# A change to a kernel

A Trainium2 kernel in Tile. Each change is traced through the code before it is run; then its result is given, and at the end why.

## The inputs

From the reference program:

~~~python
D_MODEL = 1024
BATCH = 1
SEQ = 2048
DEPTH = 1
HEAD_DIM = 64
CONV_WIDTH = D_MODEL // 2
CONV_GROUPS = CONV_WIDTH // HEAD_DIM
CONV_K = 3
LRU_WIDTH = D_MODEL
LRU_HEADS = LRU_WIDTH // HEAD_DIM
LRU_CONV_K = 4
LRU_C = 8.0
MIX_WIDTH = CONV_WIDTH + LRU_WIDTH
IN_COLS = 3 * CONV_WIDTH + 2 * LRU_WIDTH
D_FF = 4 * D_MODEL
EPS = 1e-6
kernel_name = "hymba_style_shortconv_rglru_block"
_drawn_inputs = setup_inputs
def setup_inputs(seed: int = 0) -> dict:
    key = jax.random.key(seed)
    ks = jax.random.split(key, 20)
    L = DEPTH
    nrm = jax.random.normal
    x = nrm(ks[0], (BATCH, SEQ, D_MODEL), jnp.float32)
    norm_mix_g = 1.0 + 0.02 * nrm(ks[1], (L, D_MODEL), jnp.float32)
    w_in = nrm(ks[2], (L, D_MODEL, IN_COLS), jnp.float32) * D_MODEL ** -0.5
    conv_w = nrm(ks[3], (L, CONV_K, CONV_WIDTH), jnp.float32) * CONV_K ** -0.5
    rnn_conv_w = nrm(ks[4], (L, LRU_CONV_K, LRU_WIDTH), jnp.float32) * LRU_CONV_K ** -0.5
    rnn_conv_b = 0.01 * nrm(ks[5], (L, LRU_WIDTH), jnp.float32)
    w_a = nrm(ks[6], (L, LRU_HEADS, HEAD_DIM, HEAD_DIM), jnp.float32) * HEAD_DIM ** -0.5
    b_a = 0.01 * nrm(ks[7], (L, LRU_WIDTH), jnp.float32)
    w_x = nrm(ks[8], (L, LRU_HEADS, HEAD_DIM, HEAD_DIM), jnp.float32) * HEAD_DIM ** -0.5
    b_x = 0.01 * nrm(ks[9], (L, LRU_WIDTH), jnp.float32)
    a_c = jax.random.uniform(ks[10], (L, LRU_WIDTH), jnp.float32, 0.9, 0.999)
    s = a_c ** (1.0 / LRU_C)
    lru_lambda = jnp.log(s) - jnp.log1p(-s)
    g_norm_conv = 1.0 + 0.02 * nrm(ks[11], (L, CONV_WIDTH), jnp.float32)
    g_norm_rnn = 1.0 + 0.02 * nrm(ks[12], (L, LRU_WIDTH), jnp.float32)
    w_out = nrm(ks[13], (L, MIX_WIDTH, D_MODEL), jnp.float32) * MIX_WIDTH ** -0.5
    norm_mlp_g = 1.0 + 0.02 * nrm(ks[14], (L, D_MODEL), jnp.float32)
    w_mlp_in = nrm(ks[15], (L, D_MODEL, D_FF), jnp.float32) * D_MODEL ** -0.5
    w_mlp_out = nrm(ks[16], (L, D_FF, D_MODEL), jnp.float32) * D_FF ** -0.5
    final_norm_g = 1.0 + 0.02 * nrm(ks[17], (D_MODEL,), jnp.float32)
    return {"x": x, "norm_mix_g": norm_mix_g, "w_in": w_in, "conv_w": conv_w,
            "rnn_conv_w": rnn_conv_w, "rnn_conv_b": rnn_conv_b,
            "w_a": w_a, "b_a": b_a, "w_x": w_x, "b_x": b_x,
            "lru_lambda": lru_lambda, "g_norm_conv": g_norm_conv,
            "g_norm_rnn": g_norm_rnn, "w_out": w_out, "norm_mlp_g": norm_mlp_g,
            "w_mlp_in": w_mlp_in, "w_mlp_out": w_mlp_out,
            "final_norm_g": final_norm_g}
def setup_inputs(seed=0):
    import zlib
    import numpy as np
    out = dict(_drawn_inputs(seed))
    spreads = {}
    factors = {'b_a': 28.086,
     'b_x': 21.869,
     'g_norm_conv': 82.129,
     'g_norm_rnn': 62.939,
     'norm_mlp_g': 13.776,
     'final_norm_g': 23.358}
    for name, (base, spread) in spreads.items():
        noise = np.random.default_rng([zlib.crc32(name.encode()), seed]).standard_normal(out[name].shape)
        drawn = base * np.exp(spread * noise) if base else spread * noise
        out[name] = __import__('jax').numpy.asarray(drawn.astype(out[name].dtype))
    for name, factor in factors.items():
        out[name] = (out[name] * factor).astype(out[name].dtype)
    return out
~~~

## The kernel

This version passes the check below. Parts that the changes do not touch are left out, as marked.

~~~python
# ... lines 1 to 5 stand in the diff
from concourse._compat import with_exitstack
from concourse.masks import make_identity
F32 = mybir.dt.float32
F32R = mybir.dt.float32r
AF = mybir.ActivationFunctionType
ALU = mybir.AluOpType
MUL, ADD, SUB, MAX = ALU.mult, ALU.add, ALU.subtract, ALU.max
P = 128
SEQ = 2048
D = 1024
KD = D // P
TB = 512
NB = SEQ // TB
NT = TB // P
NLRU = 8
NCONV = 4
COL_B, COL_C, COL_V, COL_X, COL_G = 0, 512, 1024, 1536, 2560
DFF = 4096
NS = DFF // 512
EPS = 1e-6
TSLOTS = 27
WSLOTS = 15
WARM = 6
AHEAD = 2
OUT_AHEAD = 2
LEAD1 = 2
SUMS1 = 4
LEAD2 = 2
IN_AHEAD = 3
SOONER = 200
PERIOD = 4
BG_FROM = 14
BG_UNITS = 24
BG_STEPS = 2
ORDER = (1, 2, 6, 5, 7, 3, 4)
# ... lines 41 to 55 left out
def block_kernel(
# ... lines 57 to 59 left out
    w_in,
    w_out,
# ... lines 62 to 69 left out
):
    nc = tc.nc
    V = nc.vector
    x = x[0]
    w_in = w_in[0]
    w_out = w_out[0]
# ... lines 76 to 79 left out
    hp = ctx.enter_context(tc.tile_pool(name="hp", bufs=2))
    tp = ctx.enter_context(tc.tile_pool(name="tp", bufs=TSLOTS))
    wp = ctx.enter_context(tc.tile_pool(name="wp", bufs=WSLOTS))
    xp = ctx.enter_context(tc.tile_pool(name="xp", bufs=3))
    sp = ctx.enter_context(tc.tile_pool(name="sp", bufs=4))
    rp = ctx.enter_context(tc.tile_pool(name="rp", bufs=1))
    dp = ctx.enter_context(
        tc.tile_pool(name="dp", bufs=2, space=bass.MemoryType.DRAM)
    )
    psp = ctx.enter_context(
        tc.tile_pool(name="psp", bufs=4, space=bass.MemoryType.PSUM)
    )
    elsewhere = set()
    def temp(name, shape=(P, 2, TB), dt=F32):
        if name in elsewhere:
            return wp.tile(list(shape), dt, tag="w", name=name)
        return tp.tile(list(shape), dt, tag="t", name=name)
    def wtile(name, shape, dt=F32):
        return wp.tile(list(shape), dt, tag="w", name=name)
    def psum(name, shape=(P, 2, TB)):
        return psp.tile(list(shape), F32, tag="ps", name=name)
    def wide(name, extra):
        return xp.tile([P, 2, TB + extra], F32, tag="x", name=name)
    def small(name):
        return sp.tile([P, NT], F32, tag=name, name=name)
    def src_col(w, col):
        v = w[:, col : col + 256].rearrange("(k p) c -> p k c", p=P)
        return [v[:, 0:4, :], v[:, 4:8, :]], (P, 4, 256)
# ... lines 108 to 116 left out
    PAIRED = 2
    UNITS = ("x0", "g0", "x1", "c0", "g1", "x2", "v0", "g2", "x3", "b0", "g3", "c1", "v1", "b1")
    COLS = dict(x=COL_X, g=COL_G, c=COL_C, v=COL_V, b=COL_B)
    for b in range(PAIRED):
        for nm in UNITS:
            units.append((nm, src_col(w_in, COLS[nm[0]] + 256 * int(nm[1]))))
        for pr in range(4):
            units.append(("oB%d" % pr, src_row(w_out, 512 + 256 * pr)))
        for pr in range(2):
            units.append(("oA%d" % pr, src_row(w_out, 256 * pr)))
# ... lines 127 to 130 left out
    def put_by(u, tiles):
        cache[units[u][0]] = []
        for part in tiles:
            row = []
            for t in part:
                d = dp.tile(list(t.shape), F32, name="d_w")
                nc.sync.dma_start(d, t.bitcast(F32))
                row.append(d)
            cache[units[u][0]].append(row)
    def is_kept(u):
        return units[u][0] in cache
    cursor = [0]
    def load_tiles(srcs, shape, name, new):
        tiles = []
        for s in srcs:
            r = new(name, shape)
            nc.sync.dma_start(r, s)
            tiles.append(r)
        return tiles
    def split_into(hi, lo, src, lo_engine=None):
        nc.scalar.copy(hi, src)
        return (lo_engine or V).tensor_tensor(lo, src, hi.bitcast(F32), SUB).ins
    def load_unit(u):
# ... lines 154 to 160 left out
        for hi_d, lo_d in zip(*cache[units[u][0]]):
            for to, d, nm in ((his, hi_d, "w_hi"), (los, lo_d, "w_lo")):
                t = wtile(nm, shape, F32R)
                made_at["sp"] = nc.sync.dma_start(t.bitcast(F32), d).ins
                to.append(t)
        splits[u] = (his, los)
    def split_unit(u, lo_engine=None):
# ... lines 168 to 174 left out
        for r in raws.pop(u):
            hi = wtile("w_hi", shape, F32R)
            lo = wtile("w_lo", shape, F32R)
            split_into(hi, lo, r, lo_engine)
            his.append(hi)
            los.append(lo)
        splits[u] = (his, los)
    def take(nm, ahead=AHEAD, lo_engine=None):
        u = cursor[0]
        assert units[u][0] == nm, (units[u][0], nm)
        cursor[0] += 1
        for v in range(u + 1, u + ahead + 1):
            load_unit(v)
        if ahead and not (u + ahead + 1 < len(units) and is_kept(u + ahead + 1)):
            load_unit(u + ahead + 1)
        for v in range(u + 1, u + ahead + 1):
            split_unit(v, lo_engine)
        if KEEP(u, NU):
            put_by(u, splits[u])
        return splits.pop(u)
    def passes(s, m):
        return [(s[0], m[0]), (s[0], m[1]), (s[1], m[0])]
    def mm_cols(ps, w, h, j, lo=0, hi=TB, ks=range(KD)):
        for k in ks:
            pl = passes(w, h)
            for i, (ws, hs) in enumerate(pl):
                nc.tensor.matmul(
                    ps[:, j, lo:hi],
                    ws[k // 4][:, k % 4, j * P : (j + 1) * P],
                    hs[:, k, lo:hi],
                    start=k == 0 and i == 0,
                    stop=k == KD - 1 and i == len(pl) - 1,
                )
    made = {}
    def col_unit(nm, h, ahead=AHEAD):
        if nm in made:
            return made.pop(nm)
        w = take(nm, ahead)
        if BG_UNITS <= cursor[0] < BG_UNITS + 9:
            for _ in range(BG_STEPS):
                step()
        ps = psum("ps_" + nm[0])
        for ks in (range(4), range(4, KD)):
            for j in range(2):
                mm_cols(ps, w, h, j, ks=ks)
        return ps
    def mm_rows(ps, y, w, j, t, first, final):
        pl = passes(y, w)
        for i, (ys, ws) in enumerate(pl):
            for half in range(2):
                nc.tensor.matmul(
                    ps[:, half, :],
                    ys[:, j, t * P : (t + 1) * P],
                    ws[j][:, 0, half * 512 : (half + 1) * 512],
                    start=first and i == 0,
                    stop=final and i == len(pl) - 1,
                )
    ident = cp.tile([P, P], F32, name="ident")
    make_identity(nc, ident)
    ones_raw = temp("ones_raw", (P, P))
    nc.gpsimd.memset(ones_raw, 1.0)
    ones_r = cp.tile([P, P], F32R, name="ones_r")
    nc.scalar.copy(ones_r, ones_raw)
    ones = ones_r.bitcast(F32)
    xt = {}
    xtt = {}
    def load_x(b, ths=(0, 1)):
        for th in ths:
            for dh in range(2):
                r = temp("x")
                r0 = b * TB + th * 256
                nc.sync.dma_start(
# ... lines 247 to 252 left out
    def load_xt(b, qs=range(4)):
        for q in qs:
            r = temp("xT")
            nc.sync.dma_start(
                r,
                x_t[q * 256 : q * 256 + 256, b * TB : b * TB + TB].rearrange(
# ... lines 259 to 264 left out
    def gain(src):
        g = temp("gain", (P, D))
        nc.sync.dma_start(g, src[None, :].broadcast_to([P, D]))
# ... lines 268 to 273 left out
    def split_gates(r):
        hi = temp("gate_hi", (P, NLRU, P), F32R)
        lo = temp("gate_lo", (P, NLRU, P), F32R)
        split_into(hi, lo, r)
        gates[:] = hi, lo, 0
    gates_kept = []
    def keep_gates():
        for t in gates[:2]:
            d = dp.tile([P, NLRU, P], F32, name="d_gate")
            nc.sync.dma_start(d, t.bitcast(F32))
            gates_kept.append(d)
# ... lines 285 to 293 left out
    nrows = sum(n for _, n in ROWS)
    prm = cp.tile([P, nrows], F32, name="prm")
    nc.sync.dma_start(prm, rows_t)
    for q in range(4):
        r = temp("xT")
        for i in range(2):
            k0 = 256 * q + 128 * i
            nc.sync.dma_start(r[:, i, :], x_t[k0 : k0 + P, 0:TB])
        xtt[0, q] = r
        if q % 2 == 0:
            raws.setdefault(0, []).append(wtile("raw", units[0][1][1]))
# ... lines 305 to 315 left out
    for nm, n in ROWS:
# ... lines 317 to 361 left out
        hi = temp("diag_hi", (P, n, P), F32R)
# ... lines 363 to 369 left out
        hi = temp("diag_hi", (P, n, P), F32R)
# ... lines 371 to 389 left out
    def new_h():
        return (
            hp.tile([P, KD, TB], F32R, tag="h", name="h_hi"),
            hp.tile([P, KD, TB], F32R, tag="h", name="h_lo"),
# ... lines 394 to 409 left out
    ):
        h = new_h()
        for _ in range(WARM):
            nc.tensor.matmul(start_x[:, 0, :P], ones_raw, ones_raw, start=True, stop=True)
        for _ in range(WARM):
            nc.tensor.matmul(start_x[:, 0, :P], ones_raw, ones_raw, start=True, stop=True)
        his = [wtile("w_hi", units[0][1][1], F32R) for _ in range(2)]
        los = [wtile("w_lo", units[0][1][1], F32R) for _ in range(2)]
# ... lines 418 to 449 left out
        raws.pop(0)
        cursor[0] = 1
# ... lines 452 to 511 left out
        hi = temp("y_hi", dt=F32R)
# ... lines 513 to 528 left out
    def stats(acc, n, nm, ps=None):
# ... lines 530 to 544 left out
    def lru_take(pr, psx, row=None):
# ... lines 546 to 552 left out
        nc.gpsimd.tensor_copy(halo[:, c0 : c0 + 2, :], xr_in[:, :, TB : TB + 3])
        return xr_in
    def lru_conv(pr, xr_in):
        c0 = 2 * pr
        xr = temp("xr")
        for j in range(2):
            c = c0 + j
            V.tensor_scalar(
                xr[:, j, :],
                xr_in[:, j, 0:TB],
# ... lines 563 to 567 left out
            for k in range(1, 4):
                V.scalar_tensor_tensor(
                    xr[:, j, :],
                    xr_in[:, j, k : k + TB],
# ... lines 572 to 577 left out
    def lru_split(xr):
        xr_hl = (temp("xr_hi", dt=F32R), temp("xr_lo", dt=F32R))
        made_at["xr_lo"] = split_into(*xr_hl, xr)
        return xr_hl
    def lru_gelu(pr, h, row=None):
# ... lines 583 to 620 left out
    def lru_scan(pr, st, acc):
# ... lines 622 to 633 left out
        nc.gpsimd.tensor_copy(state[:, c0 : c0 + 2, :], v[:, :, TB - 1 : TB])
# ... lines 635 to 646 left out
    def conv_v(pr, h, gc, row=None):
# ... lines 648 to 652 left out
        nc.gpsimd.tensor_copy(haloc[:, c0 : c0 + 2, :], cv[:, :, TB : TB + 2])
# ... lines 654 to 656 left out
        return u, cv[:, :, 0:TB]
    def conv_taps(c0, cv):
        u = temp("u")
        for j in range(2):
            c = c0 + j
            V.tensor_scalar(u[:, j, :], cv[:, j, 0:TB], par("conv_w", c), None, MUL)
            for k in range(1, 3):
                V.scalar_tensor_tensor(
                    u[:, j, :],
                    cv[:, j, k : k + TB],
# ... lines 667 to 677 left out
    def spill(nm, t):
        d = dp.tile(list(t.shape), F32, name="d_" + nm)
# ... lines 680 to 685 left out
    def split_new(src, new, nm, lo_engine=None):
        shape = list(src.shape)
        hi = new(nm + "_hi", shape, F32R)
        lo = new(nm + "_lo", shape, F32R)
        made_at["split"] = split_into(hi, lo, src, lo_engine)
        return hi, lo
    class Up:
# ... lines 693 to 697 left out
        def load(self, fs=range(2)):
            v = w1[:, 512 * self.s : 512 * self.s + 512].rearrange(
                "(h k p) (f c) -> f h p k c", p=P, h=2, f=2
            )
            for f in fs:
                pair = []
                for h in range(2):
                    r = wtile("w1", (P, 4, 256))
                    nc.sync.dma_start(r, v[f, h])
                    pair.append(r)
                if f == 0:
                    self.a11, self.a12 = pair
                else:
                    self.a21, self.a22 = pair
        def sums(self, i):
            tt = V.tensor_tensor
            if i == 6:
                self.s3 = wtile("s3", (P, 4, 256))
                tt(self.s3, self.a11, self.a21, SUB)
                tt(self.a21, self.a21, self.a22, ADD)
                self.s2 = self.a11
                tt(self.s2, self.a21, self.a11, SUB)
            if i == 3:
                tt(self.a12, self.a12, self.s2, SUB)
        def prepare(self, i):
            src = {1: "a11", 2: "a12", 6: "s2", 5: "a21", 7: "s3", 3: "a12", 4: "a22"}[i]
            self.ready[i] = split_new(getattr(self, src), wtile, "w")
        def multiply(self, i, H):
            w = self.ready.pop(i)
# ... lines 727 to 750 left out
        def drain(self, i, Z):
# ... lines 752 to 763 left out
            tt = V.tensor_tensor
# ... lines 765 to 778 left out
            elif i == 3:
                V.tensor_add(self.c12, self.w, self.c12)
                square(self.c12)
                s3 = temp("z3")
                tt(s3, self.c11, self.c12, SUB)
                keep(7, s3)
                tt(self.c12, self.c12, self.c22, ADD)
                keep(5, self.c12)
                self.z2 = temp("z2")
                tt(self.z2, self.c12, self.c11, SUB)
                keep(6, self.z2)
            elif i == 4:
# ... lines 791 to 795 left out
                tt(z4, c21, self.z2, SUB)
                keep(3, z4)
    class Down:
# ... lines 799 to 804 left out
        def load(self, a, home=None):
            r0 = 1024 * self.s + 512 * a
            v = w2[r0 : r0 + 512, :].rearrange(
                "(f j p) (e n) -> f e p j n", p=P, f=2, e=2
            )
            order = ((11, (0, 0)), (21, (1, 0)), (12, (0, 1)), (22, (1, 1)))
            for n, (nm, (f, e)) in enumerate(order):
                t = temp("w2") if home is None else home[:, n]
                nc.sync.dma_start(t, v[f, e])
                self.b[a, nm] = t
        def fetch(self, i, a, Z):
            self.z[i, a] = refill("z", Z[2 * self.s + a, i])
        def sums(self, a):
            tt = V.tensor_tensor
            b11, b12, b21, b22 = (self.b[a, n] for n in (11, 12, 21, 22))
            t3 = temp("t3")
            tt(t3, b22, b12, SUB)
            tt(b12, b12, b11, SUB)
            t2 = temp("t2")
            tt(t2, b22, b12, SUB)
            self.t.update({(1, a): b11, (2, a): b21, (3, a): b22, (5, a): b12, (6, a): t2, (7, a): t3})
# ... lines 826 to 828 left out
        def prepare(self, i, a):
            z = split_new(self.z.pop((i, a)), wtile, "z")
            self.ready[i, a] = (z, split_new(self.t[i, a] if (i, a) in self.t else self.b[a, {1: 11, 2: 21}[i]], wtile, "w"))
        def multiply(self, i, a):
            z, w = self.ready.pop((i, a))
            if a == 0 and i in (1, 2, 5):
                ps = [psum("dn") for _ in range(2)]
# ... lines 836 to 855 left out
        def multiply_last(self, after):
            pl = []
            for a in range(2):
                z, w = self.ready.pop((4, a))
                pl.append(passes(z, w))
# ... lines 861 to 891 left out
    class Finish:
# ... lines 893 to 913 left out
        def factors(self, t0, n):
            dh = 1 - self.dh
            tt = slice(t0, t0 + n)
# ... lines 917 to 919 left out
            rs = self.rs[:, tt]
            if n == 1:
                V.scalar_tensor_tensor(
                    a, self.ss[dh][:, tt], 1.0 / D, self.ss[self.dh][:, tt], MUL, ADD
                )
            else:
                V.tensor_scalar(a, self.ss[dh][:, tt], 1.0 / D, None, MUL)
                V.tensor_add(a, a, self.ss[self.dh][:, tt])
# ... lines 928 to 936 left out
        def rows(self, t0, n):
            dh = 1 - self.dh
            for t in range(t0, t0 + n):
                rs = self.rs[:, t : t + 1]
                r0 = self.b * TB + t * P
# ... lines 942 to 947 left out
        def tiles(self, other):
# ... lines 949 to 952 left out
            def take_tile(t, ps):
# ... lines 954 to 958 left out
                if held:
                    end(held.pop())
                held.append(t)
                if t == NT - 1:
                    end(held.pop())
            return take_tile
    bcs = [cp.tile([P, TB], F32, name="bcs%d" % i) for i in range(2)]
    factors = {}
    nxt = {}
    def next_part(b, n, ps=None):
# ... lines 969 to 971 left out
        if n < 4:
            th, dh = n // 2, n % 2
            r = temp("xq")
            r0 = b * TB + th * 256
# ... lines 976 to 996 left out
    def next_split(b, q, lo_engine=None):
        ks = slice(2 * q, 2 * q + 2)
        split_into(nxt["h"][0][:, ks], nxt["h"][1][:, ks], xtt[b, q], lo_engine)
    def mixers(b, h, early=None):
        def part(n):
            next_part(b + 1, n)
            if b + 1 == PAIRED:
# ... lines 1004 to 1006 left out
        row = row2 = None
        if b == 0:
            row, row2 = (row0[:, j : j + 1, :].broadcast_to([P, 2, TB]) for j in range(2))
# ... lines 1010 to 1033 left out
        xr = lru_conv(2, x_in)
        ysB[1], accB = lru_scan(1, st, accB)
        xs = lru_split(xr)
        gs = lru_gelu(2, h, row)
        x_in = lru_take(3, col_unit("x3", h), row)
        part(4)
        ysA[0], accA = conv_b(0, h, accA, u)
        st = lru_gates(2, xr, xs, gs)
        xr = lru_conv(3, x_in)
        ysB[2], accB = lru_scan(2, st, accB)
        xs = lru_split(xr)
        gs = lru_gelu(3, h, row)
        gc = conv_c(1, h, row2)
        st = lru_gates(3, xr, xs, gs)
        ysB[3], accB = lru_scan(3, st, accB)
        fold(accB)
        part(6)
        load_x(b)
        yB = split_y(ysB[0], "g_norm_rnn", 0)
        u = conv_v(1, h, gc, row)
        y1 = split_y(ysB[1], "g_norm_rnn", 2)
        ysA[1], accA = conv_b(1, h, accA, u)
        return ysA, [yB, y1] + ysB[2:], accA, accB
    def conv_stats(acc):
        fold(acc)
        return stats(acc, 512, "A")
    HALVES = {
        "x0": ("x0", "x1"), "x1": ("x2", "x3"), "g0": ("g0", "g1"), "g1": ("g2", "g3"),
        "c": ("c0", "c1"), "v": ("v0", "v1"), "b": ("b0", "b1"),
    }
# ... lines 1064 to 1159 stand in the diff
    class In(Up):
        def load(self, i):
            if (self.s, i) in sums_of:
                ds = sums_of[self.s, i]
            else:
                f, k = {1: (0, 0), 2: (0, 1), 4: (1, 1)}[i]
                ds = [part[k] for part in cache[HALVES[self.s][f]]]
            row = []
            for d, nm in zip(ds, ("w_hi", "w_lo")):
                t = wtile(nm, (P, 4, 256), F32R)
                nc.sync.dma_start(t.bitcast(F32), d)
                row.append(t)
            self.ready[i] = tuple(row)
    LAST = (6, 7, 4, 5, 3)
    def mixers2(b, H, rest, st):
        elsewhere.update(("xr", "xr_hi", "xr_lo", "r", "gi", "gc", "bq"))
        ins = {nm: In(nm) for nm in PORDER}
        seq = [(nm, i) for nm in PORDER[:2] for i in ORDER[:2]]
        seq += [(nm, i) for nm in PORDER[:2] for i in ORDER[2:]]
        seq += [(nm, i) for nm in PORDER[2:-2] for i in ORDER]
        seq += [(nm, i) for nm in PORDER[-2:] for i in ORDER[:2]]
        seq += [(nm, i) for i in LAST for nm in PORDER[-2:]]
        x_in, v_of, s_of, gc, us = {}, {}, {}, {}, {}
        accA, accB = [], []
        yA = [[None] * 2 for _ in range(2)]
        yB = [[None] * 4 for _ in range(2)]
        st.update(accA=accA, accB=accB, yA=yA, yB=yB)
        stt, ts, tt = V.scalar_tensor_tensor, V.tensor_scalar, V.tensor_tensor
        todo = {}
        def at(n, fn, *args):
            todo.setdefault(min(n, len(seq) - 1), []).append((fn, *args))
        def square(y, q):
            return nc.scalar.activation(q, y, AF.Square).ins
        def add_rows(acc, n, q):
            if not acc:
                acc.append(temp("acc"))
                acc.append([False] * 2)
# ... lines 1197 to 1203 left out
        def spill_y(y):
            d = dp.tile(list(y.shape), F32, name="d_y")
            nc.scalar.dma_start(d, y)
            return d
        class Chain:
            def __init__(self, pr, n):
                self.key, self.c0 = (pr, n), 2 * pr
            def conv(self, j):
                src = x_in[self.key] if j == 0 else x_in.pop(self.key)
# ... lines 1213 to 1216 left out
                ts(o, src[:, j, 0:TB], par("rnn_conv_w", c), par("rnn_conv_b", c), MUL, ADD)
                for k in range(1, 4):
                    stt(o, src[:, j, k : k + TB], par("rnn_conv_w", 8 * k + c), o, MUL, ADD)
            def split(self):
                self.hl = lru_split(self.xr)
# ... lines 1222 to 1261 left out
            def scan(self):
# ... lines 1263 to 1269 left out
                nc.gpsimd.tensor_copy(state[:, c0 : c0 + 2, :], v[:, :, TB - 1 : TB])
                v_of[self.key] = v
            def times(self):
                s, v = s_of[self.key], v_of[self.key]
                V.tensor_mul(s, v, s)
            def out(self):
                pr, n = self.key
                s, v = s_of.pop(self.key), v_of[self.key]
# ... lines 1278 to 1283 left out
            def add(self):
                add_rows(accB, self.key[1], v_of.pop(self.key))
        chains = [Chain(m // 2, m % 2) for m in range(8)]
        for at_n in range(PERIOD, PERIOD * 11):
            m, phase = divmod(at_n, PERIOD)
            def put(m, name, *args):
                if 0 <= m < len(chains):
                    at(at_n, getattr(chains[m], name), *args)
            if phase == 0:
                put(m - 3, "times")
                put(m - 2, "gates", 0)
                put(m - 3, "out")
            elif phase == 1:
                put(m - 3, "add")
                put(m - 2, "gates", 1)
                put(m - 2, "tanh")
            elif phase == 2:
                put(m - 2, "decay")
            else:
                put(m - 1, "split")
                put(m - 2, "scan")
# ... lines 1305 to 1311 left out
        def gelu(key):
            nc.scalar.activation(s_of[key], s_of[key], AF.Gelu_apprx_tanh)
        for n, key in ((4, (0, 0)), (14, (0, 1)), (14, (1, 1)), (27, (2, 0)), (30, (2, 1)), (30, (3, 1))):
            at(n, gelu, key)
        def with_halo(t, hal, c0, n):
            m = hal.shape[2]
            nc.gpsimd.tensor_copy(t[:, :, 0:m], hal[:, c0 : c0 + 2, :])
            nc.gpsimd.tensor_copy(hal[:, c0 : c0 + 2, :], t[:, :, TB : TB + m])
# ... lines 1320 to 1336 left out
        def complete(at_n, kind, k, f, n, t, ps):
# ... lines 1338 to 1341 left out
            if kind == "x":
# ... lines 1343 to 1345 left out
                for key in keys:
                    with_halo(x_in[key], halo, 2 * pr, n)
# ... lines 1348 to 1354 left out
            elif kind == "v":
                g = gc.pop((pr, n))
# ... lines 1357 to 1361 left out
                for key in keys:
                    cv = x_in.pop(key)
                    with_halo(cv, haloc, 2 * pr, n)
                    def taps(key=key, cv=cv):
                        us[key] = conv_taps(2 * pr, cv)
                    todo.setdefault(at_n, []).append((taps,))
            else:
                u = us.pop((pr, n))
# ... lines 1370 to 1376 left out
                todo.setdefault(at_n + 1, []).append((add_rows, accA, n, t))
# ... lines 1378 to 1392 left out
        for n in range(-IN_AHEAD, len(seq)):
            m = n + IN_AHEAD
            if m < len(seq):
                ins[seq[m][0]].load(seq[m][1])
            if n < 0:
                continue
            nm, i = seq[n]
# ... lines 1400 to 1403 left out
            for fn, *args in todo.pop(n, ()):
                fn(*args)
            rest(n)
            for fn, *args in todo.pop(n, ()):
                fn(*args)
        for fn, *args in todo.pop(len(seq)):
            fn(*args)
    def w_out_rows(b, ysB, accB, during):
        po = [psum("po") for _ in range(NT)]
        held = []
        for pr in range(4):
# ... lines 1415 to 1420 left out
            for t in range(NT):
                if pr < 2 and t == 3:
                    held.append((y, w))
# ... lines 1424 to 1426 left out
            if pr == 0 and b + 1 == PAIRED:
                next_part(b + 2, 8, po[3][:, 1, :])
            if pr == 1:
                if b + 1 <= PAIRED:
                    next_part(b + 1, 8, po[3][:, 0, :])
                rB = stats(accB, D, "B", po[3][:, 1, 0:NT])
# ... lines 1433 to 1442 left out
            ps = psum("tps", (P, KD, P))
        for k in range(KD):
            nc.tensor.transpose(ps[:, k, :], xs[:, k // 4, k % 4 * P : (k % 4 + 1) * P], ident)
        for q in range(4):
            nc.scalar.copy(r[q][:, :, t * P : (t + 1) * P], ps[:, 2 * q : 2 * q + 2, :])
    def w_out_conv(b, ysA, rA, ahead, after, held=1, between=None):
        gmlp = gain(norm_mlp_g[0])
        ws = [take("oA0", ahead=ahead), take("oA1", ahead=0)]
        ys = [
            y if isinstance(y, tuple) else split_y(y, "g_norm_conv", 2 * pr)
            for pr, y in enumerate(ysA)
        ]
        xs = []
        for t in range(NT):
            po = psum("po")
            for pr in range(2):
                for j in range(2):
                    mm_rows(po, ys[pr], ws[pr], j, t, pr == 0 and j == 0, pr == 1 and j == 1)
            if between and t == 1:
                between()
            for dh in range(2):
                xv = x_half(b, t, dh)
                V.scalar_tensor_tensor(xv, po[:, dh], rA[:, t : t + 1], xv, MUL, ADD)
            n_xs, root = norm_tile(b, t, gmlp)
            xs.append(n_xs)
            if t % 2:
                for dh in range(2):
                    keep_x[b, t // 2, dh] = spill("x2", xt[b, t // 2, dh])
            if t and t - 1 < NT - held:
# ... lines 1472 to 1478 stand in the diff
    hs = {}
    def operand(i, tiles):
        H[i] = tuple((lambda k, n=n: tiles[n][k // 2][:, k % 2, :]) for n in range(2))
        return tiles
    def new_operand(i):
        return operand(i, [[temp("H%d" % i, dt=F32R) for _ in range(2)] for _ in range(2)])
    def split_pair(i, srcs):
        t = new_operand(i)
        for q in range(2):
            split_into(t[0][q], t[1][q], srcs[q])
    def first_operands():
        r = []
        for i in (1, 2):
            w = hp.tile([P, 2, 4, TB], F32R, tag="h", name="H%d" % i)
            operand(i, [[w[:, n, 2 * q : 2 * q + 2] for q in range(2)] for n in range(2)])
            r.append(w)
        return r
    def split_first(ws, n, src):
        i, q = n // 2, n % 2
        ks = slice(2 * q, 2 * q + 2)
        split_into(ws[i][:, 0, ks], ws[i][:, 1, ks], src)
    def other_sums(r0, r1, t2, q):
        V.tensor_tensor(r0[q], r1[q], r0[q], SUB)
        V.tensor_tensor(t2[q], r1[2 + q], r0[q], SUB)
    def later_operands(n, r0, r1, t2):
        if n == 4:
            for q in range(2):
                V.tensor_tensor(r1[q], r1[2 + q], r1[q], SUB)
            split_pair(7, r1[:2])
# ... lines 1508 to 1535 left out
    class WOut:
# ... lines 1537 to 1539 left out
        def load(self, i, g):
            row = []
            for n in range(2):
                t = wtile("w_o", (P, 2, TB), F32R)
                if i > 3:
                    nc.sync.dma_start(t.bitcast(F32), out_sums[i, g][n])
                else:
                    parts = cache[OUT_ROWS[i > 1][g]][n]
                    c = 512 * (i == 3)
                    for j in range(2):
                        nc.sync.dma_start(t[:, j].bitcast(F32), parts[j][:, 0, c : c + 512])
                row.append(t)
            self.w[i, g] = row
        def split(self, i, g, src):
            hi, lo = temp("y_hi", dt=F32R), temp("y_lo", dt=F32R)
            split_into(hi, lo, src)
            self.y[i, g] = hi, lo
# ... lines 1557 to 1575 left out
    def load_x_half(b, dh):
        for th in range(2):
            r = temp("x")
            r0 = b * TB + th * 256
# ... lines 1580 to 1588 left out
    def pair_before_mlp(b, ups):
# ... lines 1590 to 1593 left out
        tt = V.tensor_tensor
        todo = [(i, g) for g in (0, 1) for i in (1, 2)] + [(i, 2) for i in (1, 2)]
        todo += [(i, g) for i in (6, 5, 3, 7, 4) for g in range(3)]
        def load(n):
            for i, g in todo[:n]:
                o.load(i, g)
            del todo[:n]
        def rest(n):
# ... lines 1602 to 1607 left out
            if n == 39:
                for k in range(2):
                    raws_y = hp.tile([P, 4, 2, TB], F32, tag="h", name="y_raw")
# ... lines 1611 to 1614 left out
            if n == 41:
                fetch(1, (3,))
                for g in B:
                    o.split(1, g, y[0, 0, g])
            if n == 42:
# ... lines 1620 to 1622 left out
                st["rB"], st["aB"] = rstd_rows(ps, D, "B")
                sums(0, wtile)
            if n == 43:
                for g in B:
                    o.split(2, g, y[0, 1, g])
                load(1)
            if n == 44:
                load(1)
            if n == 46:
                Y[1] = psum("wo_y")
                quotient(0)
                load(1)
            if n == 47:
                load(1)
# ... lines 1637 to 1639 left out
        B = (0, 1)
# ... lines 1641 to 1645 left out
        def quotient(k):
            ps = Y[1 - k][:, 0, :NT]
            stats_of(st["accA"][0], k, ps)
            q, _ = rstd_rows(ps, 512, "A%d" % k)
# ... lines 1650 to 1653 left out
        def first_sum(g, new):
            s1[g] = new("s1", (P, 2, TB))
            tt(s1[g], y[1, 0, g], y[1, 1, g], ADD)
        def third_sum(g):
            tt(y[1, 0, g], y[0, 0, g], y[1, 0, g], SUB)
# ... lines 1659 to 1661 left out
        def second_sum(g):
            tt(y[0, 0, g], s1[g], y[0, 0, g], SUB)
        def fourth_sum(g):
            tt(y[0, 1, g], y[0, 1, g], y[0, 0, g], SUB)
# ... lines 1666 to 1677 left out
        X = [psum("wo_x") for _ in range(2)]
        load(2)
        for k in range(2):
# ... lines 1681 to 1687 left out
            tt(lo, y[0, k, 2], hi.bitcast(F32), SUB)
            o.y[1 + k, 2] = hi, lo
        for t in range(NT):
            o.multiply(1, t, X, B, True, False)
# ... lines 1692 to 1699 left out
        row = bcs[1]
        for g in B:
            o.split(6, g, y[0, 0, g])
        nc.scalar.copy(row, Y[1][:, 1, :])
        load(3)
# ... lines 1705 to 1713 left out
        hi, lo = temp("y_hi", dt=F32R), temp("y_lo", dt=F32R)
# ... lines 1715 to 1717 left out
        tt(lo, y[0, 0, 2], hi.bitcast(F32), SUB)
# ... lines 1719 to 1729 left out
        def prepare(i, src, n):
            if n == 0:
                load(3)
            if n < 3:
                o.split(i, n, src[n])
# ... lines 1735 to 1741 left out
        Y = [psum("wo_w") for _ in range(2)]
# ... lines 1743 to 1752 left out
        ups[0].load((0,))
        raw0 = [temp("raw0") for _ in range(4)]
# ... lines 1755 to 1771 left out
    def turns(r0):
        r1 = [temp("r1") for _ in range(4)]
        t2 = [temp("T2") for _ in range(2)]
        h56 = []
        def rest(t, xs):
# ... lines 1777 to 1780 left out
            for q in range(2):
# ... lines 1782 to 1784 left out
                split_into(h56[0][0][q][:, :, sl], h56[0][1][q][:, :, sl], t2[q][:, :, sl])
                split_into(h56[1][0][q][:, :, sl], h56[1][1][q][:, :, sl], t1)
        return r1, t2, rest
    def mlp(b, ups, r0, r1, t2, rest, xs, turns_at, prepared):
        Z = {}
        in_mlp.append(b)
        seq = [(s, i) for s in range(3) for i in ORDER[:2]]
        seq += [(s, i) for s in range(3) for i in ORDER[2:]]
        seq += [(s, i) for s in range(3, NS) for i in ORDER]
        downs = [Down(s) for s in range(NS // 2)]
        for n in range(-LEAD1, len(seq)):
            m = n + LEAD1
            if prepared <= m < len(seq):
                ups[seq[m][0]].prepare(seq[m][1])
            m = n + SUMS1
            if 0 <= m < len(seq):
                ups[seq[m][0]].sums(seq[m][1])
            if n == -LEAD1:
                ups[1].load((0,))
                ups[0].load((1,))
            if n < 0:
                continue
            s, i = seq[n]
            ups[s].multiply(i, H)
            if s == NS - 1 and i in (3, 4):
                downs[0].prepare(1, i - 3)
            ups[s].drain(i, Z)
            if n == 0:
                ups[2].load((0,))
            for t in turns_at.get(n, ()):
                rest(t, xs[t])
# ... lines 1816 to 1824 stand in the diff
                ups[s + 1].load()
            if s == NS - 1:
                if i in (1, 2):
                    if i == 2:
                        downs[0].fetch(1, 0, Z)
                        downs[0].fetch(1, 1, Z)
                    downs[0].load(i - 1, hp.tile([P, 4, 2, 512], F32, tag="h", name="w2_first"))
                if i == 6:
                    downs[0].fetch(2, 0, Z)
                    downs[0].fetch(2, 1, Z)
                if i == 5:
                    downs[0].sums(0)
                if i == 7:
                    downs[0].sums(1)
                    downs[0].fetch(6, 0, Z)
                if i == 3:
                    for th in range(2):
                        xt[b, th, 0] = refill("x2", keep_x[b, th, 0])
        more = b + 2 < NB
        seq = [(s, i, a) for s in range(NS // 2) for i in ORDER for a in range(2)]
        fetched = 5
        for n in range(-LEAD2, len(seq)):
            m = n + LEAD2
            if m < len(seq):
                s, i, a = seq[m]
                if m > 1:
                    downs[s].prepare(i, a)
                if s and a == 0 and i in (1, 2):
                    downs[s].sums(i - 1)
                if a == 0 and i in (6, 5):
                    downs[s].last_sum(i == 5)
            for at, bb, dh in ((1, b, 1), (3, b + 1, 1), (9, b + 1, 0)):
                if n == at:
                    for th in range(2):
                        xt[bb, th, dh] = refill("x2", keep_x[bb, th, dh])
            if n < 0:
                continue
            while fetched < min(n + LEAD2 + 3, len(seq)):
                s, i, a = seq[fetched]
                downs[s].fetch(i, a, Z)
                fetched += 1
            s, i, a = seq[n]
            end = s == NS // 2 - 1
            if not (end and i == 4):
                downs[s].multiply(i, a)
                if a == 1:
                    downs[s].drain(i, b)
            elif a == 1:
# ... lines 1873 to 1879 stand in the diff
                    load_xt(b + 2)
                    hw = first_operands()
                if i in (7, 3):
                    q = 2 * (i == 3) + a
                    next_scale(b + 2, q)
                    split_first(hw, q, xtt[b + 2, q])
                if (i, a) == (3, 0):
                    load_xt(b + 3)
                if i == 4:
                    for q in (2 * a, 2 * a + 1):
                        next_scale(b + 3, q)
            if end and (i, a) == (5, 0):
                ends = [Finish(b, 0), Finish(b + 1, 1)]
                ends[0].first()
            if end and (i, a) == (3, 1):
                for t in range(NT):
                    ends[0].add(t, None)
            if end and (i, a) == (7, 1):
                ends[1].first()
        if more:
            xr0, xr1 = ([xtt[b + 2 + n, q] for q in range(4)] for n in range(2))
            xt2 = [temp("T2") for _ in range(2)]
            for q in range(2):
                other_sums(xr0, xr1, xt2, q)
            split_pair(6, xt2)
            hs["r"] = xr0, xr1, xt2
    for b in range(0, NB, 2):
        ups = [Up(s, b < PAIRED) for s in range(NS)]
        if b < PAIRED:
            ysA, ysB, accA, accB = mixers(b, h)
            load_xt(b + 1)
            def during(pr):
                next_scale(b + 1, pr)
                if pr == 0:
                    next_h()
                next_split(b + 1, pr)
            w_out_rows(b, ysB, accB, during)
            raw0 = [temp("raw0") for _ in range(4)]
            xs = w_out_conv(b, ysA, conv_stats(accA), 2, lambda t, xs: turn(xs, t, raw0))
            h = nxt["h"]
            h0 = []
            keep_gates()
            def early():
                turn(xs[-1], NT - 1, raw0)
                h0.extend(spill("h0", r) for r in raw0)
            ysA, ysB, accA, accB = mixers(b + 1, h, early)
            r0 = []
            hw = []
            def during(pr):
                if pr == 0:
                    r0.extend(refill("h0", d) for d in h0)
                    hw.extend(first_operands())
                split_first(hw, pr, r0[pr])
                if pr == 3:
                    ups[0].load((0,))
            w_out_rows(b + 1, ysB, accB, during)
            rA = conv_stats(accA)
            r1, t2, rest = turns(r0)
            with tc.manual_schedule(engines={nc.tensor.engine}):
                xs = w_out_conv(b + 1, ysA, rA, 1, rest, 2)
                mlp(b, ups, r0, r1, t2, rest, xs, {0: (2,), 1: (3,)}, 0)
        else:
            with tc.manual_schedule(
                engines={nc.tensor.engine, nc.scalar.engine, nc.vector.engine}
            ):
                xs, r0 = pair_before_mlp(b, ups)
            r1, t2, rest = turns(r0)
            with tc.manual_schedule(engines={nc.tensor.engine}):
                mlp(b, ups, r0, r1, t2, rest, xs, {0: (0, 2), 1: (1,), 2: (3,)}, 2)
_INS = ["x", "w_in", "w_out", "norm_mlp_g", "w_mlp_in", "w_mlp_out", "final_norm_g",
        "x_t", "rows_t", "gate_w"]
_OUTS = [((1, 2048, 1024), "float32")]
def kernel(**inputs):
    import numpy as _np
    import concourse.bacc as _bacc
    import concourse.tile as _tile
    from concourse import mybir as _mybir
    from concourse.bass_utils import run_bass_kernel_spmd as _run
    nc = _bacc.Bacc("TRN2", target_bir_lowering=False, num_devices=1, dynamic_dma_scratch_size=2048)
    arrays, args = {}, []
    def rows(name):
        if name == "b_x_swapped":
            return inputs["b_x"].reshape(-1, 2, P // 2)[:, ::-1].reshape(-1, P)
        return inputs[name].reshape(-1, P)
    def gate_w():
        both = [_np.asarray(inputs[n]).reshape(NLRU, 2, P // 2, P // 2) for n in ("w_a", "w_x")]
        heads = [
            _np.concatenate([both[(g + e) % 2][:, e] for g in range(2)], axis=-1)
# ... lines 1968 to 1970 left out
    made = {
        "x_t": lambda: inputs["x"][0].T,
        "rows_t": lambda: _np.concatenate([rows(n) for n, _ in ROWS]).T,
        "gate_w": gate_w,
    }
    for name in _INS:
# ... lines 1977 to 1979 left out
        args.append(nc.dram_tensor(f"in_{name}_dram", a.shape, _mybir.dt.from_np(a.dtype), kind="ExternalInput").ap())
    for i, (shape, dtype) in enumerate(_OUTS):
        dt = _mybir.dt.from_np(_np.dtype(dtype))
        args.append(nc.dram_tensor(f"out_{i}_dram", shape, dt, kind="ExternalOutput").ap())
# ... lines 1984 to 1987 left out
~~~

## The check

Each version is built for the chip and then run in the instruction-level simulator with its race detector on. The run must end, and the outputs must be finite and agree with the reference within bounds. A version can fail by a data race, a semaphore race, a deadlock, NaN or inf, wrong values, a read of memory that it has not written, or a refusal by the build. The simulator fills memory that was never written with NaN and refuses most reads of bytes that still belong to an earlier tile. Tile gives a tile its slot at its first write; tiles of one tag take their slots in the order in which the code first writes them, while other ready work may be reordered; a deadlock over slots is found when the kernel is built.

## Change 1, to the kernel above

~~~diff
--- before.py
+++ after.py
@@ -1,5 +1,4 @@
 from contextlib import ExitStack
-from itertools import chain
 import concourse.bass as bass
 import concourse.tile as tile
 from concourse import mybir
@@ -1064,96 +1063,92 @@
     PORDER = ("x0", "g0", "x1", "g1", "c", "v", "b")
     sums_of = {}
     in_mlp = []
+    OUT_ROWS = (("oB0", "oB1", "oA0"), ("oB2", "oB3", "oA1"))
+    out_sums = {}
     def prepare_sums():
         tt = V.tensor_tensor
-        W = [P, 4, 256]
-        def load(nm, f, k):
-            t = xp.tile(W, F32, tag="x", name="w_in") if in_mlp else temp("w_in", W)
-            unit = HALVES[nm][f]
-            nc.sync.dma_start(t, src_col(w_in, COLS[unit[0]] + 256 * int(unit[1]))[0][k])
-            return t
-        def split(src):
+        last = []
+        def tile_of(nm, W):
+            return xp.tile(W, F32, tag="x", name=nm) if in_mlp else temp(nm, W)
+        def col_loader(nm):
+            W = [P, 4, 256]
+            def load(f, k):
+                t = tile_of("w_in", W)
+                unit = HALVES[nm][f]
+                nc.sync.dma_start(t, src_col(w_in, COLS[unit[0]] + 256 * int(unit[1]))[0][k])
+                return t
+            return load, W
+        def row_loader(g):
+            W = [P, 2, TB]
+            def load(kh, dh):
+                t = tile_of("w_out", W)
+                nm = OUT_ROWS[kh][g]
+                row = 256 * int(nm[2]) + (512 if nm[1] == "B" else 0)
+                v = w_out[row : row + 256, :].rearrange("(j p) n -> p j n", p=P)
+                nc.sync.dma_start(t, v[:, :, 512 * dh : 512 * dh + 512])
+                return t
+            return load, W
+        def split(src, W):
             hi = temp("sum_hi", W, F32R)
             split_into(hi, src.bitcast(F32R), src)
             return hi
-        def put(nm, i, hi, src):
+        def put(into, key, hi, src, W):
             row = []
             for t in (hi.bitcast(F32), src):
                 d = dp.tile(W, F32, name="d_sum")
                 nc.sync.dma_start(d, t)
                 row.append(d)
-            sums_of[nm, i] = row
+            into[key] = row
         for nm in PORDER:
-            a11, a21, a22 = load(nm, 0, 0), load(nm, 1, 0), load(nm, 1, 1)
+            load, W = col_loader(nm)
+            if last:
+                put(*last.pop())
+            a21, a11, a22 = load(1, 0), load(0, 0), load(1, 1)
             yield
             yield
             s3 = temp("s3", W)
             tt(s3, a11, a21, SUB)
             tt(a21, a21, a22, ADD)
             yield
-            a12 = load(nm, 0, 1)
+            a12 = load(0, 1)
             tt(a11, a21, a11, SUB)
-            hi = split(s3)
+            hi = split(s3, W)
             yield
-            put(nm, 7, hi, s3)
-            hi = split(a21)
+            put(sums_of, (nm, 7), hi, s3, W)
+            hi = split(a21, W)
             yield
-            put(nm, 5, hi, a21)
+            put(sums_of, (nm, 5), hi, a21, W)
             tt(a12, a12, a11, SUB)
+            hi = split(a11, W)
             yield
-            hi = split(a11)
+            put(sums_of, (nm, 6), hi, a11, W)
+            last.append((sums_of, (nm, 3), split(a12, W), a12, W))
             yield
-            put(nm, 6, hi, a11)
-            hi = split(a12)
-            yield
-            put(nm, 3, hi, a12)
-            yield
-    OUT_ROWS = (("oB0", "oB1", "oA0"), ("oB2", "oB3", "oA1"))
-    out_sums = {}
-    def prepare_out_sums():
-        tt = V.tensor_tensor
-        W = [P, 2, TB]
-        def load(g, kh, dh):
-            t = xp.tile(W, F32, tag="x", name="w_out") if in_mlp else temp("w_out", W)
-            nm = OUT_ROWS[kh][g]
-            row = 256 * int(nm[2]) + (512 if nm[1] == "B" else 0)
-            v = w_out[row : row + 256, :].rearrange("(j p) n -> p j n", p=P)
-            nc.sync.dma_start(t, v[:, :, 512 * dh : 512 * dh + 512])
-            return t
-        def split(src):
-            hi = temp("sum_hi", W, F32R)
-            split_into(hi, src.bitcast(F32R), src)
-            return hi
-        def put(i, g, hi, src):
-            row = []
-            for t in (hi.bitcast(F32), src):
-                d = dp.tile(W, F32, name="d_sum")
-                nc.sync.dma_start(d, t)
-                row.append(d)
-            out_sums[i, g] = row
         for g in range(3):
-            b12, b11, b22 = load(g, 0, 1), load(g, 0, 0), load(g, 1, 1)
+            load, W = row_loader(g)
+            put(*last.pop())
+            b12, b11, b22 = load(0, 1), load(0, 0), load(1, 1)
             yield
             yield
             t3 = temp("t3", W)
             tt(t3, b22, b12, SUB)
             tt(b12, b12, b11, SUB)
             yield
-            b21 = load(g, 1, 0)
+            b21 = load(1, 0)
             tt(b22, b22, b12, SUB)
-            hi = split(t3)
+            hi = split(t3, W)
             yield
-            put(7, g, hi, t3)
-            hi = split(b12)
+            put(out_sums, (7, g), hi, t3, W)
+            hi = split(b12, W)
             yield
-            put(5, g, hi, b12)
+            put(out_sums, (5, g), hi, b12, W)
             tt(b21, b21, b22, SUB)
-            hi = split(b22)
+            hi = split(b22, W)
             yield
-            put(6, g, hi, b22)
-            hi = split(b21)
+            put(out_sums, (6, g), hi, b22, W)
+            last.append((out_sums, (4, g), split(b21, W), b21, W))
             yield
-            put(4, g, hi, b21)
+        put(*last.pop())
     def step():
         with tc.issue_after(made_at["sp"]):
             steps[0] += next(background, 0) is None
@@ -1472,7 +1467,7 @@
                 with tc.issue_after(root):
                     after(t - 1, xs[t - 1])
         return xs
-    background = chain(prepare_sums(), prepare_out_sums())
+    background = prepare_sums()
     steps = [0]
     keep_x = {}
     H = {}
@@ -1816,9 +1811,8 @@
             if n == 4:
                 ups[1].load((1,))
             later_operands(n, r0, r1, t2)
-            if b < PAIRED and BG_FROM <= n < len(seq) - 9 and i != 3:
-                for _ in range(1 + (n % 3 != 0)):
-                    step()
+            if b < PAIRED and BG_FROM <= n < len(seq) - 7 and i != 3:
+                step()
             if i == 3 and s == 0:
                 ups[2].load((1,))
             if i == 5 and s >= 2 and s + 1 < NS:
@@ -1873,7 +1867,7 @@
                 downs[s].multiply_last(ends[1].tiles(ends[0]))
             if i == 7 and s + 1 < NS // 2:
                 downs[s + 1].load(a)
-            if more and n > 6 and (a == 0 or i == 6) and (s < NS // 2 - 1 or i in (1, 2)):
+            if more and n > 6 and (a == 0 or i in (6, 5)) and (s < NS // 2 - 1 or i in (1, 2)):
                 step()
             if more and s == NS // 2 - 1:
                 if (i, a) == (6, 1):
~~~

### Trace

1. Hunks in order.
 - Import: `chain` is dropped.
 - Generators: `prepare_sums` absorbs `prepare_out_sums`. `OUT_ROWS` and `out_sums` move up, and `split` and `put` gain a shape argument. The column loads become a21, a11, a22. The final put of each group is deferred through `last`. Tags touched: "t" (27 slots), "x" (3 slots), and `d_sum` in DRAM.
 - `background = prepare_sums()`.
 - `mlp` up-phase: one step per trip, limit `len(seq) - 7`.
 - `mlp` down-phase: an extra step for i = 5, a = 1.

2. Names and shapes. `load, W = col_loader(nm)` gives [128, 4, 256]; `row_loader` gives [128, 2, 512]. Both are 4096 bytes per partition, which fits a "t" or "x" slot. `put(*last.pop())` passes (into, key, hi, src, W), matching the signature. `chain` is no longer called in the printed lines. Keys written are `sums_of` (nm, 7/5/6/3) and `out_sums` (7/5/6/4, g). `In.load` takes 1, 2, 4 from `cache`, and `WOut.load` uses `out_sums` for `i > 3`. Every key read has a writer, if the generator finishes.

3. Does `last` ever pop empty? For x0, `if last:` skips. Each later group pops one and appends one. The first row group pops b's i = 3, and the line after the loop pops row 2's i = 4. This closes.

4. Does the generator finish? Old yields: 9 × 7 columns + 7 × 3 rows = 84, so 85 calls. New yields: 7 × 7 + 7 × 3 = 70, so 71 calls are needed for the closing put.
 - `col_unit`: `BG_UNITS <= cursor[0] < BG_UNITS + 9` covers cursor 24 to 32, nine units × 2 = 18.
 - Up-phase, len(seq) = 56: old n = 14..46 without i = 3 (14, 19, 26, 33, 40) is 28 trips, ten of them multiples of 3, so 10 + 18 × 2 = 46. New n = 14..48, also without 47, is 29.
 - Down-phase: old 3 + 8 + 8 + 2 = 21; new 4 + 9 + 9 + 2 = 24.
 Old: 18 + 46 + 21 = 85. New: 18 + 29 + 24 = 71. Both are exact, which also confirms that the nine units really make 18 calls although some callers are left out.

5. "x" slots inside `mlp`. a21, a11 and a22 fill three. a22 ends at `tt(a21, a21, a22, ADD)`, so a12 has a slot. At the next group the deferred put is written before the three loads, so all three tiles can be released by DMAs ahead of the loads on the sync queue. This closes. The arithmetic is unchanged too: a11 becomes a21 + a22 − a11, and a12 − a11 is formed before `split(a11, W)` replaces a11 by its low part.

6. Where does the generator stand when the 18 early calls end? Old: 18 = 2 × 9, so x0 and g0 were completely put and nothing stayed open. New: 14 calls finish two groups, and four more enter x1. Call 15 puts g0's i = 3 and loads a21, a11, a22; 16 is empty; 17 makes s3 and the sums; 18 does `a12 = load(0, 1)`, forms a11 and `hi = split(s3, W)`. `in_mlp` is still empty, so `tile_of` used `temp`: five tiles of tag "t" are open, namely a21, a11, a12, s3 and hi.

7. When is call 19? Cursor 32 is c1 of the second mixer. The next call is in `mlp` at `BG_FROM <= n`; n = 14 is (1, 3), excluded by `i != 3`, so it is n = 15. The five tiles stay open across `w_out_rows`, `w_out_conv`, `turns` and n = 0..14. Can they leave earlier by reordering? Call 19's `put` of s3 and hi needs no new "t" tile. The hi part of a21 is a new "t" tile, and a tag's tiles are first written in code order, so it comes after every "t" tile of n < 15. a21 and a11 wait for their own hi parts, and a12 likewise. Three slots are therefore pinned, leaving 24.

8. Are 24 enough before n = 15? Operands first. `first_operands` puts H1 and H2 in `hp`. `new_operand` makes four `temp` tiles for each of H5, H6, H7, H3 and H4. `multiply(i, H)` uses each of them for every s from 0 to 7, so none is released before s = 7. The first i = 4 is n = 10, so by then 5 × 4 = 20 slots are held.

9. Next the partial results. The first six trips run i = 1, 2 for s = 0, 1, 2, so P1 and P1 + P2 wait for later products; printed i = 3 code reads `self.w`, `self.c11`, `self.c12` and `self.c22`. Each is an output of [128, 2, 512], one slot. At n = 10, s = 1 and s = 2 still hold `c11`: two slots, total 22. For s = 0, i = 4 reads `self.z2`, made by `temp("z2")`, and c21, and writes z4: up to three more, total 25.

10. Could those results live elsewhere? The lines that allocate `self.w` and `self.c11` are left out. PSUM has four `ps` slots and the products cycle through them, so six waiting results cannot stay there. "x" has three slots. "w" has 15, against raw weights of three Ups at four each plus `s3` and the hi/lo pairs. Tag "t" is the one that fits, and the printed z tiles use it. `BG_FROM = 14` starts the background after s = 0 has ended, with s = 1 nearly done.

11. Trip n = 9 as a second count: H5, H6, H7, H3, H4 = 20; s = 1, 2 hold 2; s = 0 holds c11, c12, c22 = 3, making 25, before it writes z3. Adding the three pinned tiles gives 28, above 27. At n = 10 it is 20 + 2 + 3 + 3 = 28.

12. Does the excess only delay, or does it close a cycle? The blocked "t" tile at n = 9 or 10 waits for a slot. The operands are released only after their products of s = 7. The results of s = 1 and 2 are released after products behind the blocked one, as `manual_schedule` fixes the TensorE order. The pinned a21, a11, a12 wait for hi tiles that come after the blocked tile in the tag's order. No release can come first, so the wait is circular.

13. Remaining places. `issue_after(made_at["sp"])` still wraps each `next`. The closing put of call 71 falls in the down-phase, before `pair_before_mlp` loads `out_sums`. The DRAM tiles keep their name, number and size. Nothing adds an unordered access; Tile supplies the waits.

14. Weighing: the numeric path and the step count close exactly. The fault is the half-done x1 group that carries three unreleasable "t" slots through the fullest stretch of the up-phase, where the old split of 18 = 2 × 9 carried none. The residual doubt is the unprinted allocation in `drain`. Forecast: the build finds a slot deadlock in pool `tp`.

Verdict before the run: it deadlocks (chance of passing: 23 in 100).

### Result

The version deadlocked.

~~~text
DeadlockException: Deadlock detected!
Tile w2_first_6125 (needed by I-6126, InstDMACopy from kernel.py::812) is waiting for a slot of tag 'h' of pool 'hp' (bufs=2); all of that tag's slots are held by H1_3623, H2_3624.
Tile H4_4396 (needed by I-4400, InstTensorCopy from kernel.py::150) is waiting for a slot of tag 't' of pool 'tp' (bufs=27); all of that tag's slots are held by H3_4356, H3_4357, H3_4358, H3_4359, H5_3939, H5_3940, H5_3941, H5_3942, H6_3935, H6_3936, H6_3937, H6_3938, H7_4313, H7_4314, H7_4315, H7_4316, h0_3619, h0_3621, s3_3226, snap_4117, snap_4240, snap_4305, snap_4392, sum_hi_3232, w_in_3161, w_in_3163, w_in_3229.
Tile w_lo_4519 (needed by I-4521, InstTensorTensor from kernel.py::151) is waiting for a slot of tag 'w' of pool 'wp' (bufs=15); all of that tag's slots are held by s3_4408, w1_4078, w1_4119, w1_4121, w1_4307, w1_4309, w1_4514, w1_4516, w_hi_4404, w_hi_4439, w_hi_4472, w_hi_4518, w_lo_4405, w_lo_4440, w_lo_4473.
If the tiles on a line above must be live at the same time, raise bufs= for their tag or give some of them another tag.
  line 1978, in kernel: with _tile.TileContext(nc) as tc:
~~~

## Trying a fix

Steps 6 and 7 found this. `H4_4396` lacks a slot among the 27 of `tp`: `w_in_3161`, `w_in_3163`, `w_in_3229`, `s3_3226` and `sum_hi_3232` are the open x1 group, five beside 16 H tiles, two `h0` and four `snap`. The `hp` and `wp` lines likely follow.

~~~diff
--- before.py
+++ after.py
@@ -34,5 +34,5 @@
 SOONER = 200
 PERIOD = 4
-BG_FROM = 14
+BG_FROM = 16
 BG_UNITS = 24
 BG_STEPS = 2
@@ -1106,5 +1106,6 @@
             a21, a11, a22 = load(1, 0), load(0, 0), load(1, 1)
             yield
-            yield
+            if in_mlp:
+                yield
             s3 = temp("s3", W)
             tt(s3, a11, a21, SUB)
@@ -1124,4 +1125,6 @@
             put(sums_of, (nm, 6), hi, a11, W)
             last.append((sums_of, (nm, 3), split(a12, W), a12, W))
+            if not in_mlp:
+                put(*last.pop())
             yield
         for g in range(3):
@@ -1812,5 +1815,5 @@
                 ups[1].load((1,))
             later_operands(n, r0, r1, t2)
-            if b < PAIRED and BG_FROM <= n < len(seq) - 7 and i != 3:
+            if b < PAIRED and BG_FROM <= n < len(seq) - 6 and i != 3:
                 step()
             if i == 3 and s == 0:
~~~

The 18 early calls now close x0, g0 and x1 at six calls each, deferred put included, so no background tile crosses into `mlp`. Later work needs 4 × 7 + 3 × 7 + 1 = 50 calls; 29 + 24 = 53 are offered. Starting at n = 16 leaves at most one background "t" tile over an i = 3 trip, and the up-phase ends holding only "x" loads. The risk is slot pressure in the second mixer or the down-phase, whose allocations are partly unprinted. Chance of passing: 77 in 100.

The patched version passed the check.

The run confirms that closing x1 before `mlp` cures the fault, for the check, which ran on no chip. "at most one background "t" tile" counts each put's tiles as gone at its call. No run tests the six-call groups, `BG_FROM = 16` or the limit `len(seq) - 6` alone. Given up are a yield after the loads and the deferred put in the three early groups. Three of the 53 later calls are spare.

## Why change 1 failed

The rule is in the section on the check: tiles of one tag are first written in the order of the code. The `sum_hi` tiles that `a21`, `a11` and `a12` still need before their puts therefore stand behind H4 and cannot come first to free them. Before the change 18 = 2 × 9 protected these lines: the early calls ended on a group's last yield with its puts issued.

On a chip. The build stops while the instructions are being ordered, so no program exists and nothing reaches a chip.

The trace in hindsight. Steps 6, 7 and 12 decided it: 18 calls against 7 yields leave x1 open, and the tag order closes the circle.

Step 7 is false in "Three slots are therefore pinned, leaving 24": five were held at the stop, leaving 22. Step 14 repeats the three. Why the s3 tile and its hi part had not left is likely the DMA order, which is not shown.

Step 11's "making 25" is not the count at the stop: the list shows 16 H, four snap and two h0 tiles, so 22, with no z3. Adding the five gives 27, not its 28.

Steps 9 and 10 rested on left-out `drain` lines. The result settles that H5, H6, H7 and H3 are held when H4 blocks; what the snap tiles hold is not printed. The counts 85, 71, 29 and 24 recompute.

The patched version keeps 18 early calls and closes three groups with them.

To carry over. When the number of yields per group of a background generator, or the number of calls to it, changes, recompute where the early calls stop, list the tiles still open there, and add them to the tag's demand up to the next call. A deferred store keeps its tiles open as well: count them, and flush it before that stretch where the sum exceeds the tag's slots.
